# A change to a kernel

A Trainium2 kernel in raw Bass. Each change is traced through the code before it is run; then its result is given, and at the end why.

## The inputs

From the reference program:

~~~python
D_MODEL = 1024
BATCH = 1
SEQ = 256
DEPTH = 2
HEAD_DIM = 64
DSA_HEADS = 4
DSA_TOPK = 256
IDX_HEADS = 8
IDX_DIM = 32
FOX_HEADS = 6
NSA_HEADS = 6
NSA_KV_GROUPS = 2
NSA_HPG = NSA_HEADS // NSA_KV_GROUPS
NSA_CMP_LEN = 32
NSA_CMP_STRIDE = 16
NSA_SEL_BLOCK = 64
NSA_SEL_N = 16
NSA_WINDOW = 512
NSA_Q_BLOCK = 64
Q_BLOCK = 128
ROPE_THETA = 10000.0
LN_EPS = 1e-5
ALPHA = (2.0 * DEPTH) ** 0.25
BETA = (8.0 * DEPTH) ** -0.25
DSA_W = DSA_HEADS * HEAD_DIM
FOX_W = FOX_HEADS * HEAD_DIM
NSA_W = NSA_HEADS * HEAD_DIM
NSA_KV_W = NSA_KV_GROUPS * HEAD_DIM
MIX_W = DSA_W + FOX_W + NSA_W
IN_WIDTH = sum(w for _, w in IN_SPLITS)
MIX_WIDTH = D_MODEL
CONV_WIDTH = MIX_WIDTH // 2
CONV_GROUPS = 4
CONV_WIN = 31
DN_WIDTH = MIX_WIDTH - CONV_WIDTH
DN_HEADS = 4
DN_HEAD_DIM = DN_WIDTH // DN_HEADS
SHORT_CONV = 4
CHUNK = 64
D_FF_DENSE = 2816
N_EXPERTS = 8
TOP_K = 2
D_FF_EXPERT = 3584
N_DENSE = (DEPTH + 1) // 2
N_MOE = DEPTH // 2
DEEPNORM_ALPHA = (2 * DEPTH) ** 0.25
def setup_inputs(seed=0):
    out = dict(first_inputs(seed))
    for name, value in second_inputs(seed + 1).items():
        if name != "x":
            out[name + "_2"] = value
    return out
def setup_inputs(seed=0):
    import zlib
    import numpy as np
    out = dict(_drawn_inputs(seed))
    spreads = {}
    factors = {'b_ada': 8.0,
     'cmp_pe': 8.0,
     'ln_g': 2.718,
     'ln_b': 2.946,
     'conv_dw_b_2': 5.875,
     'conv_ln_g_2': 5.596,
     'conv_ln_b_2': 7.428,
     'out_norm_g_2': 8.0}
    for name, (base, spread) in spreads.items():
        noise = np.random.default_rng([zlib.crc32(name.encode()), seed]).standard_normal(out[name].shape)
        drawn = base * np.exp(spread * noise) if base else spread * noise
        out[name] = __import__('jax').numpy.asarray(drawn.astype(out[name].dtype))
    for name, factor in factors.items():
        out[name] = (out[name] * factor).astype(out[name].dtype)
    return out
~~~

## The kernel

This version passes the check below. Parts that the changes do not touch are left out, as marked.

~~~python
import math
from contextlib import ExitStack
import numpy as np
import concourse.bass as bass
from concourse import mybir
P = 128
D = 1024
T = 256
NT = T // P
KD = D // P
DEPTH = 2
HD = 64
DSA_HEADS, FOX_HEADS, NSA_HEADS, NSA_GROUPS = 4, 6, 6, 2
# ... lines 14 to 23 left out
NEG = -1e30
TAKEN = -3e38
# ... lines 26 to 61 left out
def constants():
    r = np.arange(P)
    row, col = r[:, None], r[None, :]
    parts, later = {}, {}
    parts["ident"] = (row == col).astype(np.float32)
    parts["causal"] = np.where(col <= row, 0.0, NEG).astype(np.float32)
    later["tri_le"] = (row <= col).astype(np.float32)
    later["tri_lt"] = (row < col).astype(np.float32)
    parts["ones"] = np.ones((P, P), np.float32)
# ... lines 71 to 86 left out
    for i in range(NT):
        t = i * P + r
        cm[:, i] = np.where(cend[None, :] <= t[:, None], 0.0, NEG)[:, None, :]
# ... lines 90 to 96 left out
    later["iota"] = np.broadcast_to(r[None, :], (P, P)).astype(np.float32)
# ... lines 98 to 103 left out
    at = {}
# ... lines 105 to 116 left out
        self.bank, self.fill, self.free_before, self.free_after = bank, fill, free_before, free_after
class Jobs:
    def __init__(self):
        self.fills, self.frees, self.of = [0] * 8, [0] * 8, {}
    def add(self, name, bank, frees=1):
        self.fills[bank] += 1
        before = self.frees[bank]
        self.frees[bank] += frees
        self.of[name] = Job(bank, self.fills[bank], before, self.frees[bank])
    def __getitem__(self, name):
        return self.of[name]
def attention_groups():
    out = []
    for kind in ("fox", "cmp", "win", "slc", "dsa"):
# ... lines 131 to 138 left out
GROUPS = attention_groups()
# ... lines 140 to 143 left out
MIX_COL = {"dsa": 0, "fox": 256, "cmp": 640, "win": 640, "slc": 640}
# ... lines 145 to 148 left out
ROPE_AT = {r[0]: n for n, r in enumerate(ROPES)}
# ... lines 150 to 152 left out
def plan_first(jobs, l):
    def add(name, bank, frees=1):
        jobs.add((l, name), bank, frees)
# ... lines 156 to 162 left out
    add("fv0", 2); add("fv1", 3); add("ff", 4)
# ... lines 164 to 191 left out
LAST_USE = {"ada0": "ada0", "ada1": "ada1", "ada2": "ada2", "ada3": "ada3", "ada4": "gb0", "ada5": "gb1",
            "idx_q": "ikw", "dsa_q": "dkv", "fox_v": "ff", "fox_q": "fq2", "fox_k": "fk2", "nsa_q": "nq2",
# ... lines 194 to 204 left out
def plan_mixer(jobs, m):
    def add(name, bank, frees=1):
        jobs.add(("mix", m, name), bank, frees)
# ... lines 208 to 211 left out
    for n, name in enumerate(("k01", "k23", "q01", "q23", "v01", "v23")):
# ... lines 213 to 235 left out
    def add(name, bank, frees=1):
        jobs.add(("ffn", 0, name), bank, frees)
# ... lines 238 to 245 left out
    def add(name, bank, frees=1):
        jobs.add(("moe", 0, name), bank, frees)
# ... lines 248 to 254 left out
def build(nc, A, out_dram):
# ... lines 256 to 307 left out
    ctx = ExitStack()
    with ctx:
        def sb(name, shape, dtype=fp32):
            return place[0].enter_context(nc.sbuf_tensor(name, shape, dtype))
        place = [ctx]
        semaphores = {}
        def S(name):
            if name not in semaphores:
                semaphores[name] = ctx.enter_context(nc.semaphore(name))
            return semaphores[name]
        shared = ExitStack()
        place[0] = shared
        ring = sb("ring", [P, RING, SLOT])
        uT = sb("uT", [P, KD, T])
        shared.close()
        place[0] = ctx
        ring_r = sb("ring_r", [P, RING, SLOT], fp32r)
        uT_r = sb("uT_r", [P, KD, T], fp32r)
        const, const2 = sb("const", [P, NCONST]), sb("const2", [P, NCONST2])
        x = sb("x", [P, NT, D])
        rows = sb("rows", [P, P])
        vecs = sb("vecs", [P, P])
        lng, lnb = sb("lng", [P, D]), sb("lnb", [P, D])
        lnst = sb("lnst", [P, NT, 2, 6])
        lnmv = sb("lnmv", [P, NT, 4])
        router_w = sb("router_w", [P, KD, NE])
        items = sb("items", [P, 4 * NE + 1], mybir.dt.int32)
        first = ExitStack()
        place[0] = first
        perow = sb("perow", [P, HD])
        pe_sb = sb("pe_sb", [P, DEPTH, 2, CMP_LEN])
        w2 = sb("w2", [HD, DEPTH, 2, HD])
        b_f = sb("b_f", [FOX_HEADS, DEPTH])
        gate1p = sb("gate1p", [P, D])
        adac = sb("adac", [P, 16])
        raw = {n: sb(f"raw_{n}", [P, k, T]) for n, k, _, _ in ROPES}
        rope_t2 = sb("rope_t2", [P, 2, 2 * T])
        rot = {n: sb(f"rot_{n}", [P, k, T]) for n, k, _, _ in ROPES}
        ksS, kwS = sb("ksS", [P, T]), sb("kwS", [P, T])
        iw = sb("iw", [P, NT, IDX_HEADS])
        dv = sb("dv", [P, NT, HD])
# ... lines 349 to 355 stand in the diff
        chrep = sb("chrep", [HD, NSA_GROUPS, NSA_HPG, NCMP])
        kcT = sb("kcT", [P, NSA_GROUPS, NCMP])
        vblk = sb("vblk", [NHC, NSA_HEADS, HD])
# ... lines 359 to 365 stand in the diff
        cmp_s = sb("cmp_s", [P, NT, NSA_HEADS, NCMP])
        otmp = sb("otmp", [P, NSA_HEADS * HD])
        stat = sb("stat", [P, 4, 4, 8])
        first.close()
        second = ExitStack()
        place[0] = second
        wba = sb("wba", [P, KD, 2 * DH])
        cvrow = sb("cvrow", [P, 2, P])
        cvec = sb("cvec", [P, 2, P])
        decay_in = sb("decay_in", [P, 2, DH])
        ong = sb("ong", [P, DK])
        hpad = sb("hpad", [P, 4, T + CONV_WIN - 1])
        cacc = sb("cacc", [P, 4, T])
        sig = sb("sig", [P, 4, T])
        cn = sig[:, :, :].rearrange("p f t -> p (f t)").rearrange("p (i n) -> p i n", i=NT)
        ptap = sb("ptap", [P, 2, T])
        qkvpad = sb("qkvpad", [P, 12, T + SHORT - 1])
        over = qkvpad[:, :, :].rearrange("p f t -> p (f t)")
        Lw, LT, attn = (over[:, 1024 * n:1024 * n + 1024].rearrange("p (i n) -> p i n", i=NT) for n in range(3))
        qkv = sb("qkv", [P, 12, T])
        sq = sb("sq", [P, 8, T])
        X, XT = (sq[:, 4 * n:4 * n + 4, :].rearrange("p f t -> p (f t)").rearrange("p (i n) -> p i n", i=NT) for n in range(2))
        sz = sb("sz", [P, NT, 512])
        ktok = sb("ktok", [P, NT, 512])
        vnew = ktok
        kT = sb("kT", [P, DH, T])
        vb = sb("vb", [P, NT, 512])
        kdec = sb("kdec", [P, 512])
# ... lines 394 to 406 left out
        second.close()
        third = ExitStack()
        place[0] = third
# ... lines 410 to 414 left out
        third.close()
        fourth = ExitStack()
        place[0] = fourth
# ... lines 418 to 433 left out
        fourth.close()
        place[0] = ctx
        bank = [ctx.enter_context(nc.psum_tensor(f"bank{b}", [P, 512], fp32)) for b in range(8)]
        def C(name, n=P):
            a, b = CONST_AT[name]
            return (const2 if name in CONST2 else const)[0:n, a:b]
# ... lines 440 to 477 left out
            def link(ins):
                count[0] += 1
                ins.then_inc(sem, 1)
                eng.wait_ge(sem, count[0])
# ... lines 482 to 486 left out
        def _(sp):
# ... lines 488 to 511 left out
            for n, (name, k, width, src) in enumerate(loads):
# ... lines 513 to 517 left out
                for q, piece in enumerate(src):
# ... lines 519 to 525 left out
                if name[-1] == "k":
# ... lines 527 to 532 left out
                    for r, w in enumerate(("conv_dw_b_2", "conv_ln_g_2", "conv_ln_b_2")):
# ... lines 534 to 569 left out
        def _(pe):
# ... lines 571 to 587 left out
            def feats(l, job, *parts):
                j = jobs[l, job]
                b = take(pe, j)
                for n, (name, c0, width) in enumerate(parts):
# ... lines 592 to 602 left out
            nc.tensor.transpose(bank[6][:, 0:40], rows[0:40, :], C("ident", 40)[:, 0:40]).then_inc(S("vecs_T"), 1)
            pe.wait_ge(S("small_loaded"), 48)
            nc.tensor.transpose(bank[5][0:HD, 0:P], perow[:, :], C("ident")).then_inc(S("pe_T"), 1)
            pe.wait_ge(S("vecs_ready"), 1)
            pe.wait_ge(S("pe_ready"), 2)
            def shift_scale(l, q):
# ... lines 609 to 612 left out
                for m in range(4):
                    last = mm(b[:, m:m + 1], w[:, 0, m * P:(m + 1) * P], C("ones")[:, 0:1], start=True, stop=True)
# ... lines 615 to 617 left out
            for l in range(DEPTH):
# ... lines 619 to 622 left out
                for m in range(4):
                    j = jobs[l, f"xT{m}"]
                    b = take(pe, j)
                    for kk in range(2):
                        for i in range(NT):
                            last = nc.tensor.transpose(b[:, kk * T + i * P:kk * T + (i + 1) * P],
                                                       x[:, i, (2 * m + kk) * P:(2 * m + kk + 1) * P], C("ident"))
# ... lines 630 to 648 left out
                for i in range(NT):
                    j = jobs[l, f"fv{i}"]
                    done(tok(take(pe, j), l, "fox_v", 0, FOX_HEADS * HD, i, 0), j)
                feats(l, "ff", ("fox_f", 0, FOX_HEADS))
# ... lines 653 to 655 left out
                for n, (i, heads) in enumerate(ISCORES):
                    j = jobs[l, f"is{n}"]
                    b = take(pe, j)
                    keys = (i + 1) * P
                    for m, h in enumerate(heads):
                        r = slice(IDX_DIM * (h % 4), IDX_DIM * (h % 4 + 1))
                        last = mm(b[:, m * keys:(m + 1) * keys], rot["iq"][r, h // 4, i * P:(i + 1) * P],
                                  rot["ik"][r, 0, 0:keys], start=True, stop=True)
# ... lines 664 to 676 left out
                for i in range(NT):
                    for m, name in enumerate(("nsa_vs", "nsa_vw")):
# ... lines 679 to 703 left out
                            last = mm(b[:, :], uT[:, k, i * P:(i + 1) * P], w[:, k, :], start=(k == 0), stop=(k == KD - 1))
                        done(last, j)
                j = jobs[l, "ckv"]
                b = take(pe, j)
                pe.wait_ge(S("ch_ready"), l + 1)
                mm(b[0:HD, 0:30], w2[:, l, 0, :], ch[:, 2, 0, :], start=True, stop=True)
                done(mm(b[0:NHC, HD:2 * HD], chrep[:, :, :, :], w2[:, l, 1, :], start=True, stop=True), j)
                def ada_gate(c):
                    j = jobs[l, f"gb{c}"]
                    b = take(pe, j)
                    pe.wait_ge(S("ada_summed"), 4 + 2 * l + c + 1)
                    w = weights(pe, (l, f"ada{4 + c}"))
                    done(mm(b[:, :], C("ones"), w[:, 0, :], start=True, stop=True), j)
                def head_qk(kind, h):
                    r = slice(HD * (h % 2), HD * (h % 2 + 1))
                    if kind == "dsa":
                        return rot["dq"][r, h // 2, :], rot["dk"][r, 0, :]
                    if kind == "fox":
                        return fq[r, h // 2, :], fk[r, h // 2, :]
                    g = h // NSA_HPG
                    if kind == "cmp":
                        src = raw["nq01"][r, h // 2, :] if h < 4 else raw["nq2"][r, 0, :]
                        return src, kcT[r, g, :]
                    q = rot["nq01"][r, h // 2, :] if h < 4 else rot["nq2"][r, 0, :]
                    straight, swapped = (rot["ks"][:, 0, :], ksS) if kind == "slc" else (rot["kw"][:, 0, :], kwS)
                    return q, (straight if g == h % 2 else swapped)[r, :]
                def scores(n):
                    kind, i, heads, keys = GROUPS[n]
                    j = jobs[l, f"S{n}"]
# ... lines 733 to 738 stand in the diff
                        copied(pe, jobs[l, "ckv"])
                        copied(pe, jobs[l, "vsw"])
                        copied(pe, jobs[l, "dkv"])
                        pe.wait_ge(S("rope_done"), NR * (l + 1))
                    if kind == "dsa" and heads[0] == 0:
                        pe.wait_ge(S("sel_ready"), NT * l + i + 1)
                    first = [True]
                    def add(o, w, m):
                        ins = mm(o, w, m, start=first[0], stop=False, skip_group_check=True)
                        first[0] = False
                        return ins
                    def head(m):
                        q, k = head_qk(kind, heads[m])
# ... lines 752 to 759 stand in the diff
                    view = b[:, 0:nh * keys].rearrange("p (h s) -> p h s", h=nh)
                    if kind == "cmp":
# ... lines 762 to 770 stand in the diff
                            last = head(m)
                    done(last, j)
                def transposes(n):
                    kind, i, heads, keys = GROUPS[n]
                    j = jobs[l, f"T{n}"]
                    b = take(pe, j)
                    if kind == "cmp":
                        pe.wait_ge(S("cmp_p_ready"), NT * l + i + 1)
                    else:
                        copied(pe, jobs[l, f"S{n}"])
                    if kind == "cmp":
                        last = nc.tensor.transpose(b[0:NHC, 0:P], p_sb[:, n % 2, 0:NHC], C("ident"))
                    else:
                        for c in range(len(heads) * keys // P):
                            last = nc.tensor.transpose(b[:, c * P:(c + 1) * P], p_sb[:, n % 2, c * P:(c + 1) * P], C("ident"))
                    done(last, j)
                def outputs(n):
                    kind, i, heads, keys = GROUPS[n]
                    j = jobs[l, f"O{n}"]
                    b = take(pe, j)
                    copied(pe, jobs[l, f"T{n}"])
                    if kind == "cmp":
                        last = mm(b[:, 0:NSA_HEADS * HD], pT[0:NHC, n % 2, 0:P], vblk[:, :, :], start=True, stop=True)
                    else:
                        nk = keys // P
                        for m, h in enumerate(heads):
                            for c in range(nk):
                                if kind == "dsa":
                                    v = dv[:, c, :]
                                elif kind == "fox":
# ... lines 801 to 818 left out
                for i in range(NT):
                    pe.wait_ge(S("mix_ready"), NT * l + i + 1)
                    for half in range(2):
                        j = jobs[l, f"yT{i}{half}"]
                        b = take(pe, j)
                        for kk in range(4):
                            k = 4 * half + kk
                            last = nc.tensor.transpose(b[:, kk * P:(kk + 1) * P], mix[:, i, k * P:(k + 1) * P], C("ident"))
# ... lines 827 to 837 left out
            def transpose_x(key, q, wait_copies=True):
                banks = [take(pe, jobs[(*key, f"xT{m}")]) for m in range(4)]
                for i in range(NT):
                    pe.wait_ge(S("x_ready"), NT * (q - 1) + i + 1)
                    for m in range(4):
                        for kk in range(2):
                            last = nc.tensor.transpose(banks[m][:, kk * T + i * P:kk * T + (i + 1) * P],
                                                       x[:, i, (2 * m + kk) * P:(2 * m + kk + 1) * P], C("ident"))
# ... lines 846 to 854 left out
            def transposes4(b, src):
                for h in range(4):
                    last = nc.tensor.transpose(b[:, h * P:(h + 1) * P], src(h), C("ident"))
                return last
            pe.wait_ge(S("const2_loaded"), 16)
            def mixer(m):
# ... lines 861 to 881 left out
                nc.tensor.transpose(b[:, 0:n0], cvrow[0:n0, 0, :], C("ident", n0)[:, 0:n0])
                done(nc.tensor.transpose(b[:, P:P + n1], cvrow[0:n1, 1, :], C("ident", n1)[:, 0:n1]), j)
# ... lines 884 to 901 left out
                for i in range(NT):
                    mm(b[:, DH * i:DH * i + DH], C("tri_le"), sm["g"][:, i, 0:DH], start=True, stop=True)
                    last = mm(b[:, 8 + DH * i:8 + DH * i + DH], C("ones"), sm["g"][:, i, 0:DH], start=True, stop=True)
                done(last, j)
                for i in range(NT):
                    j = J(f"dm{i}")
                    b = take(pe, j)
                    for h in range(DH):
                        mm(b[:, hs_(h)], sm["g"][:, i, h:h + 1].broadcast_to([P, P]), C("tri_le"), start=(h == 0), stop=False,
                           skip_group_check=True)
                    done(mm(b[:, :].rearrange("p (h c) -> p h c", h=DH), C("ident"),
                            C("causal").unsqueeze(1).broadcast_to([P, DH, P]), start=False, stop=True, skip_group_check=True), j)
# ... lines 914 to 916 left out
                for i in range(NT):
                    for f in range(8):
                        last = mm(b[:, 8 * i + f:8 * i + f + 1], sq[:, f, tile(i)], C("ones")[:, 0:1], start=True, stop=True)
# ... lines 920 to 1016 left out
            def dense():
                J = lambda name: jobs["ffn", 0, name]
                transpose_x(("ffn", 0), DEPTH + 1, wait_copies=False)
                for n in range(NFF):
                    hi, lo = ff_parts(n)
                    for side, name in enumerate("gu"):
# ... lines 1023 to 1036 left out
                def down(n, tokens):
                    hi, lo = ff_parts(NFF + n)
                    rows_in = loads[load_at["ffn", 0, f"down{n}"]][1]
                    for kk in range(rows_in):
# ... lines 1041 to 1043 left out
                        for i in tokens:
                            for step, (a, w) in enumerate(((h_hi, hi), (h_hi, lo), (h_lo, hi))):
# ... lines 1046 to 1066 left out
            def turn_picks():
                for i in range(NT):
                    last = nc.tensor.transpose(bank[6][:, i * P:(i + 1) * P], pickc[:, i, :], C("ident"))
                last.then_inc(S("picks_full"), 1)
            def experts():
# ... lines 1072 to 1084 left out
                for to, w in ((NE, "tri_lt"), (2 * NE, "ones")):
                    mm(b[:, to:to + NE], C("ones"), chosen[:, 0, :], start=True, stop=False)
# ... lines 1087 to 1095 left out
                def turn_hidden(n, q):
# ... lines 1097 to 1099 left out
                    for f in range(4):
                        last = nc.tensor.transpose(bank[4 + q % 2][:, f * P:(f + 1) * P], ht[:, q % 2, f * P:(f + 1) * P], C("ident"))
# ... lines 1102 to 1151 left out
        def _(act):
# ... lines 1153 to 1165 left out
            for l in range(DEPTH):
# ... lines 1167 to 1187 left out
                for i in range(NT):
                    j = jobs[l, f"fv{i}"]
                    free(copy(fv[:, i, :], filled(act, j)[:, 0:FOX_HEADS * HD]), j)
                copied(act, jobs[l, "ff"])
                link(go(ff[:, 1, :], ff[:, 0, :], ACT.Abs))
                link(go(ff[:, 2, :], ff[:, 1, :], ACT.Exp, scale=-1.0))
                go(ff[:, 1, :], ff[:, 2, :], ACT.Ln, bias=1.0).then_inc(S("log1p_ready"), 1)
# ... lines 1195 to 1227 left out
                for n, (kind, i, heads, keys) in enumerate(GROUPS):
# ... lines 1229 to 1243 left out
                    for m in range(len(heads)):
                        last = go(p_sb[:, n % 2, m * keys:(m + 1) * keys], b[:, m * keys:(m + 1) * keys], ACT.Exp,
# ... lines 1246 to 1256 left out
            def mixer(m):
# ... lines 1258 to 1274 left out
                for n, name in enumerate(QKV):
# ... lines 1276 to 1385 left out
                go(long[:, 0, 0:1], gates[:, 0, 0:1], ACT.Silu).then_inc(S("silu_table"), 1)
                act.wait_ge(S("items_ready"), 1)
                nitems = act.value_load(items[0:1, 4 * NE:4 * NE + 1], min_val=NE, max_val=2 * NE - 1)
                act.wait_ge(S("x_ready"), NT * (NORMS - 1))
                with act.Fori(0, nitems) as n:
                    for p in range(NPIECE):
                        act.wait_ge(piece_loaded[p % MOE_RING], n * (16 * NPIECE // MOE_RING) + 16 * (p // MOE_RING + 1))
                        copy(piece_hi(p), piece_raw(p)).then_inc(S("hi_ready"), 1)
                        if p == 2:
                            act.wait_ge(S("picks_full"), n + 1)
                            copy(pickT[:, :, :], bank[6][:, 0:NT * P].rearrange("p (i s) -> p i s", i=NT)).then_inc(S("picks_copied"), 1)
                        q = (p - 4) // 4
                        if p % 4 == 0 and 0 <= q < NQ:
                            act.wait_ge(S("piece_used"), n * NPIECE + (4 * q + 2))
                            go(hse[:, q % 2, :], bank[2 * (q % 2)][:, :], ACT.Silu).then_inc(S("gate_silu"), 1)
                        q = (p - 10) // 4
                        if p % 4 == 2 and 0 <= q < NQ:
                            act.wait_ge(S("hidden_turned"), n * NQ + (q + 1))
                            copy(he_hi[:, 4 * q:4 * q + 4, :], bank[4 + q % 2][:, :].rearrange("p (f s) -> p f s", f=4))\
                                .then_inc(S("he_hi_ready"), 1)
                    act.wait_ge(S("piece_used"), n * NPIECE + NPIECE)
                    copy(ye[:, 0:512], bank[6][:, :])
                    copy(ye[:, 512:D], bank[7][:, :]).then_inc(S("ye_copied"), 1)
                norm_scale(NORMS - 1)
            mixer(0)
            dense()
            mixer(1)
            experts()
        @block.gpsimd
# ... lines 1415 to 1420 stand in the diff
                    if NR * l + n >= 2:
                        pool.wait_ge(S("rope_done"), NR * l + n - 1)
                    nc.gpsimd.tensor_tensor(rope_t2[0:r, n % 2, 0:tiles * T].rearrange("p (a t) -> p a t", a=tiles),
                                            raw[name][0:r, :, :], C(f"cos{dim}", r).unsqueeze(1).broadcast_to([r, tiles, T]),
                                            ALU.mult).then_inc(S("cos_half"), 1)
                for step in range(4 * KD if l + 1 < DEPTH else 0):
                    q, k = step // KD, step % KD
                    pool.wait_ge(S("ada_scaled"), step + 1)
                    if k:
                        w = ring[:, load_at[l + 1, f"ada{q}"] % RING, :].rearrange("p (k n) -> p k n", k=KD)
                        ins = nc.gpsimd.tensor_tensor(w[:, 0, :], w[:, 0, :], w[:, k, :], ALU.add)
                        if k < KD - 1:
                            link(ins)
                        else:
                            ins.then_inc(S("ada_next"), 1)
            def mixer(m):
                J = lambda name: jobs["mix", m, name]
                pool.wait_ge(S("x_ready"), NT * (DEPTH + 2 * m))
                nc.gpsimd.memset(eps_col[:, :], RMS_EPS)
                nc.gpsimd.memset(hpad[:, :, 0:CONV_WIN - 1], 0.0)
                nc.gpsimd.memset(qkvpad[:, :, 0:SHORT - 1], 0.0).then_inc(S("pads_ready"), 1)
                f = 3
                copied(pool, J("vw"))
                pool.wait_ge(S("pads_ready"), m + 1)
                copied(pool, J("c_val23"))
                acc = cacc[:, f, :]
                link(nc.gpsimd.tensor_scalar(acc, hpad[:, f, 0:T], cvec[:, 0, f:f + 1], cvec[:, 1, 48 + f:49 + f],
                                             ALU.mult, ALU.add))
                for t in range(1, CONV_WIN):
# ... lines 1450 to 1455 left out
                for s in range(1, LEVELS):
                    a = CONST_AT["levels"][0] + s * P
                    for i in range(NT):
# ... lines 1459 to 1462 left out
                        nc.gpsimd.tensor_tensor(NsT[:, i, :].rearrange("p (h c) -> p h c", h=DH),
                                                LT[:, i, :].rearrange("p (h c) -> p h c", h=DH),
                                                const2[:, a:a + P].unsqueeze(1).broadcast_to([P, DH, P]),
# ... lines 1466 to 1470 left out
        def _(dve):
            link = chain(dve, S("dve_chain"))
            tt, ts, stt = nc.vector.tensor_tensor, nc.vector.tensor_scalar, nc.vector.scalar_tensor_tensor
            def free(ins, j):
                ins.then_inc(bank_free[j.bank], 1)
            def rope(l, name):
# ... lines 1477 to 1481 left out
                free(tt(rope_t1[0:r, n % 2, 0:w].rearrange("p (a t) -> p a t", a=tiles),
                        b[0:r, 0:w].rearrange("p (a t) -> p a t", a=tiles),
                        C(f"sin{dim}", r).unsqueeze(1).broadcast_to([r, tiles, T]), ALU.mult), j)
# ... lines 1485 to 1498 left out
            def norm(q, i, z):
                link(nc.vector.bn_aggr(lnmv[:, i, 0:2], lnst[:, i, :, :]))
                ts(lnmv[:, i, 1:2], lnmv[:, i, 1:2], LN_EPS, None, ALU.add).then_inc(S("var_ready"), 1)
                dve.wait_ge(S("norm_rows"), 32 * (q + 1))
                link(stt(x[:, i, :], z[:, i, :], lnmv[:, i, 0:1], lng[:, :], ALU.subtract, ALU.mult))
                dve.wait_ge(S("std_ready"), NT * q + i + 1)
                link(nc.vector.reciprocal(lnmv[:, i, 3:4], lnmv[:, i, 2:3]))
                stt(x[:, i, :], x[:, i, :], lnmv[:, i, 3:4], lnb[:, :], ALU.mult, ALU.add).then_inc(S("x_ready"), 1)
            def half_stats(i, c, z):
                link(nc.vector.bn_stats(lnst[:, i, c, :], z[:, i, 512 * c:512 * c + 512]))
            def residual(q, key, name, z):
                for i in range(NT):
                    for c in range(2):
# ... lines 1512 to 1514 left out
                        free(stt(z[:, i, cs], x[:, i, cs], ALPHA, b[:, :], ALU.mult, ALU.add), j)
# ... lines 1516 to 1524 left out
            def shift_scale(l, q):
# ... lines 1526 to 1528 left out
                free(stt(adac[:, part], b[:, 0:4], 0.0 if q < 2 else 1.0, vec_bada(l)[:, part], ALU.add, ALU.add), j)
            def ada_step(l, q, k):
                w = weights(dve, (l, f"ada{q}"))
                if k == 0:
                    link(ts(w[:, 0, :], w[:, 0, :], vec_c(0), None, ALU.mult))
                    return
                ins = stt(w[:, 0, :], w[:, k, :], vec_c(k), w[:, 0, :], ALU.mult, ALU.add)
                if k < KD - 1:
                    link(ins)
                else:
                    ins.then_inc(S("ada_summed"), 1)
            for q in range(4):
                for k in range(KD):
                    ada_step(0, q, k)
            for q in range(4):
                shift_scale(0, q)
            for l in range(DEPTH):
                for q in range(4):
                    copied(dve, jobs[l, f"ada{q}"])
                for m in (0, 2):
                    j = jobs[l, f"xT{m}"]
                    b = filled(dve, j)
                    for k in (2 * m, 2 * m + 1):
                        last = ts(uT[:, k, :], b[:, (k % 2) * T:(k % 2 + 1) * T], adac[:, 8 + k:9 + k], adac[:, k:k + 1],
                                  ALU.mult, ALU.add)
                    free(last, j)
                rope(l, "iq")
                rope(l, "ik")
                j = jobs[l, "ff"]
                b = filled(dve, j)
                free(ts(ff[:, 0, :], b[0:FOX_HEADS, 0:T], b_f[:, l:l + 1], None, ALU.add), j)
                rope(l, "dq")
# ... lines 1561 to 1569 stand in the diff
                    keys = (i + 1) * P
                    for m, h in enumerate(heads):
                        r = relu[:, n % 2, m * keys:(m + 1) * keys]
                        acc = isc[:, i, 0:keys]
                        if h == 0:
                            ins = ts(acc, r, iw[:, i, h:h + 1], None, ALU.mult)
                        else:
                            ins = stt(acc, r, iw[:, i, h:h + 1], acc, ALU.mult, ALU.add)
                        if m < len(heads) - 1:
                            link(ins)
                    ins.then_inc(S("isc_steps"), 1)
                    dve.wait_ge(S("isc_steps"), NIS * l + n + 1)
                rope(l, "nq01")
                j = jobs[l, "kcvc"]
                b = filled(dve, j)
                for v in range(2):
                    for g in range(NSA_GROUPS):
                        rows_g = slice(HD * g, HD * g + HD)
                        taps = b[rows_g, v * T:(v + 1) * T].rearrange("p (c r) -> p r c", r=CMP_STRIDE)
                        for par in range(2):
                            for hi in range(2):
                                last = tt(blk[HD * par:HD * par + HD, v, 8 * hi:8 * hi + 8, g, :],
                                          taps[:, par:CMP_STRIDE:2, hi:hi + NCMP],
                                          pe_sb[rows_g, l, v, CMP_STRIDE * hi + par:CMP_STRIDE * (hi + 1):2]
                                          .unsqueeze(2).broadcast_to([HD, 8, NCMP]), ALU.add)
                free(last, j)
                rope(l, "nq2")
                rope(l, "ks")
                j = jobs[l, "ch"]
                b = filled(dve, j)
                dve.wait_ge(S("ch_exp"), l + 1)
                link(ts(ch[:, 1, :, :], ch[:, 0, :, :], 1.0, None, ALU.add))
                link(nc.vector.reciprocal(ch[:, 0, :, :], ch[:, 1, :, :]))
                free(tt(ch[:, 2, :, :], b[0:HD, 0:60].rearrange("p (v c) -> p v c", v=2), ch[:, 0, :, :], ALU.mult), j)
                copied(dve, j)
                nc.vector.tensor_copy(chrep[:, :, :, :], ch[:, 2, 1, :].rearrange("p (g c) -> p g c", g=2)
                                      .unsqueeze(2).broadcast_to([HD, NSA_GROUPS, NSA_HPG, NCMP])).then_inc(S("ch_ready"), 1)
                rope(l, "kw")
                copied(dve, jobs[l, "kwg"])
                link(ts(sgate[:, :, :], sgate[:, :, :], 1.0, None, ALU.add))
                link(nc.vector.reciprocal(sgate[:, :, :], sgate[:, :, :]))
                for i in range(NT):
                    keys = (i + 1) * P
                    link(tt(isc[:, i, keys - P:keys], isc[:, i, keys - P:keys], C("causal"), ALU.add))
                    cur, nxt = isc, isw
                    for k in range(TOPK // 8):
# ... lines 1616 to 1623 stand in the diff
                free(tt(vblk[:, :, :], b[0:NHC, HD:2 * HD].unsqueeze(1).broadcast_to([NHC, NSA_HEADS, HD]),
                        C("cmp_block", NHC).rearrange("p (h d) -> p h d", h=NSA_HEADS), ALU.mult), j)
                dve.wait_ge(S("gate_bias"), 16 * (l + 1))
                def gate(c):
                    j = jobs[l, f"gb{c}"]
                    b = filled(dve, j)
                    gc = gate1p[:, 512 * c:512 * c + 512]
                    free(stt(gc, b[:, :], 1.0, gc, ALU.add, ALU.add), j)
                def row_max(n):
                    kind, i, heads, keys = GROUPS[n]
                    j = jobs[l, f"S{n}"]
                    b = filled(dve, j)
                    nh = len(heads)
                    nmax = stat[:, n % 4, 0, 0:nh]
                    view = b[:, 0:nh * keys].rearrange("p (h s) -> p h s", h=nh)
                    ins = nc.vector.tensor_reduce(nmax, view, AX, ALU.max, negate=True)
                    ins.then_inc(S("max_ready"), 1)
                    if kind == "cmp":
                        dve.wait_ge(S("max_ready"), NG * l + n + 1)
                        free(tt(cmp_s[:, i, :, :], view, nmax.unsqueeze(2).broadcast_to([P, nh, keys]), ALU.add), j)
                def copy_pT(n):
                    kind, i, heads, keys = GROUPS[n]
                    j = jobs[l, f"T{n}"]
                    b = filled(dve, j)
                    if kind == "cmp":
                        dve.wait_ge(S("cmp_p_ready"), NT * l + i + 1)
                        link(nc.vector.tensor_reduce(stat[:, n % 4, 1, 0:NSA_HEADS],
                                                     p_sb[:, n % 2, 0:NHC].rearrange("p (h c) -> p h c", h=NSA_HEADS), AX, ALU.add))
                        free(nc.vector.tensor_copy(pT[0:NHC, n % 2, 0:P], b[0:NHC, 0:P]), j)
                    else:
                        w = len(heads) * keys
                        free(nc.vector.tensor_copy(pT[:, n % 2, 0:w], b[:, 0:w]), j)
                def mixed(n):
                    kind, i, heads, keys = GROUPS[n]
                    j = jobs[l, f"O{n}"]
                    nh = len(heads)
                    rinv, cf = stat[:, n % 4, 2, 0:nh], stat[:, n % 4, 3, 0:nh]
                    if kind in ("dsa", "fox"):
                        link(nc.vector.reciprocal(cf, stat[:, n % 4, 1, 0:nh]))
                    else:
                        link(nc.vector.reciprocal(rinv, stat[:, n % 4, 1, 0:nh]))
                        g0 = GATE_OF[kind] * NSA_HEADS + heads[0]
                        g = sgate[:, i, g0:g0 + nh]
                        if kind == "cmp":
                            v0 = CONST_AT["cmp_valid"][0] + i
                            link(stt(cf, rinv, const[:, v0:v0 + 1], g, ALU.mult, ALU.mult))
# ... lines 1670 to 1672 left out
                    o = b[:, 0:nh * HD].rearrange("p (h d) -> p h d", h=nh)
                    c0 = MIX_COL[kind] + heads[0] * HD
                    dst = mix[:, i, c0:c0 + nh * HD]
                    by = cf.unsqueeze(2).broadcast_to([P, nh, HD])
                    if kind in ("win", "slc"):
                        tmp = otmp[:, 0:nh * HD]
                        free(tt(tmp.rearrange("p (h d) -> p h d", h=nh), o, by, ALU.mult), j)
                        copied(dve, j)
                        link(tt(dst, dst, tmp, ALU.add))
                    else:
                        free(tt(dst.rearrange("p (h d) -> p h d", h=nh), o, by, ALU.mult), j)
# ... lines 1684 to 1705 left out
                for i in range(NT):
                    for c in range(2):
# ... lines 1708 to 1712 left out
                        link(stt(mix[:, i, cs], x[:, i, cs], ALPHA, mix[:, i, cs], ALU.mult, ALU.add))
# ... lines 1714 to 1721 left out
            def mixer(m):
# ... lines 1723 to 1726 left out
                per_head = lambda a: a.unsqueeze(2).broadcast_to([P, DH, P])
                all_heads = lambda a: a.unsqueeze(1).broadcast_to([P, DH, P])
# ... lines 1729 to 1744 left out
                tt(sm["z"][:, :, 0:DH], sm["logit"][:, :, DH:2 * DH], decay_in[:, 1, :].unsqueeze(1).broadcast_to([P, NT, DH]),
# ... lines 1746 to 1751 left out
                def taps(n):
                    for t in range(taken[0], min(taken[0] + n, CONV_WIN)):
                        for f in range(3):
                            src, w = hpad[:, f, t:t + T], cvec[:, 0, 4 * t + f:4 * t + f + 1]
                            if t == 0:
                                ins = ts(cacc[:, f, :], src, w, cvec[:, 1, 48 + f:49 + f], ALU.mult, ALU.add)
                            else:
                                ins = stt(cacc[:, f, :], src, w, cacc[:, f, :], ALU.mult, ALU.add)
# ... lines 1760 to 1765 left out
                for n, name in enumerate(QKV):
                    for half in range(2):
                        copied(dve, J(f"{name}{2 * half}{2 * half + 1}"))
                        for t in range(SHORT):
                            for f in range(4 * n + 2 * half, 4 * n + 2 * half + 2):
                                w = 12 * t + QKV_CHUNK[name] + f - 4 * n
                                src, tap = qkvpad[:, f, t:t + T], cvec[:, 1, w:w + 1]
                                if t == 0:
                                    ins = ts(qkv[:, f, :], src, tap, None, ALU.mult)
                                else:
                                    ins = stt(qkv[:, f, :], src, tap, qkv[:, f, :], ALU.mult, ALU.add)
# ... lines 1777 to 1781 left out
                link(ts(sm["eb"][:, :, 0:DH], sm["eb"][:, :, 0:DH], 1.0, None, ALU.add))
                link(nc.vector.reciprocal(sm["beta"][:, :, 0:DH], sm["eb"][:, :, 0:DH]))
                link(stt(sm["soft"][:, :, 0:DH], sm["z"][:, :, 0:DH], 0.0, sm["zl"][:, :, 0:DH], ALU.max, ALU.add))
                tt(sm["g"][:, :, 0:DH], sm["soft"][:, :, 0:DH], sm["ea"][:, 0:1, 0:DH].broadcast_to([P, NT, DH]), ALU.mult)\
# ... lines 1786 to 1788 left out
                link(ts(sm["ncum"][:, :, 0:DH], b[:, 0:8].rearrange("p (i h) -> p i h", i=NT), -1.0, None, ALU.mult))
                free(tt(sm["rest"][:, 0, 0:DH], b[:, 8:12], sm["ncum"][:, 0, 0:DH], ALU.add), j)
                j = J("ss")
                free(ts(sm["ss"][:, :, :], filled(dve, j)[:, 0:16].rearrange("p (i n) -> p i n", i=NT), L2_EPS, None, ALU.add), j)
# ... lines 1793 to 1798 left out
                link(ts(sm["rq"][:, :, 0:DH], sm["rnorm"][:, :, DH:], DK ** -0.5, None, ALU.mult))
# ... lines 1800 to 1807 left out
                link(stt(sm["nbe"][:, 1, 0:DH], sm["beta"][:, 1, 0:DH], -1.0, sm["coef"][:, 1, 0:DH], ALU.mult, ALU.mult))
                for i in range(NT):
# ... lines 1810 to 1812 left out
                    for h in range(DH):
                        last = stt(Lw[:, i, hs_(h)], b[:, hs_(h)], sm["beta"][:, i, h:h + 1], decay[:, i, hs_(h)], ALU.mult, ALU.mult)
# ... lines 1815 to 1820 left out
                for i in range(NT):
                    copied(dve, J(f"A{i}"))
                    link(tt(by_head(X[:, i, :]), by_head(Lw[:, i, :]), all_heads(C("level0")), ALU.mult))
                    link(tt(by_head(X[:, i, :]), by_head(X[:, i, :]), all_heads(C("ident")), ALU.add))
                    copied(dve, J(f"LT{i}"))
                    link(tt(by_head(XT[:, i, :]), by_head(LT[:, i, :]), all_heads(const2[:, lv:lv + P]), ALU.mult))
                    tt(by_head(XT[:, i, :]), by_head(XT[:, i, :]), all_heads(C("ident")), ALU.add).then_inc(S("x_first"), 1)
                dve.wait_ge(S("x_first"), NT * (m + 1))
                for s in range(1, LEVELS):
                    if s == 1:
                        for i in range(NT):
# ... lines 1832 to 1834 left out
                            ts(cmv[:, i, 1:2], cmv[:, i, 1:2], LN_EPS, None, ALU.add).then_inc(S("cvar_ready"), 1)
                    if s == 2:
                        for i in range(NT):
# ... lines 1838 to 1841 left out
                            free(ts(cn[:, i, :], b[:, :], cmv[:, i, 0:1], cmv[:, i, 3:4], ALU.subtract, ALU.mult), j)
# ... lines 1843 to 1853 left out
                for h in range(DH):
                    last = stt(vb[:, 1, hs_(h)], b[:, hs_(h)], sm["nbe"][:, 1, h:h + 1], vb[:, 1, hs_(h)], ALU.mult, ALU.add)
# ... lines 1856 to 1878 left out
            def dense():
                J = lambda name: jobs["ffn", 0, name]
                def split_lo(m):
# ... lines 1882 to 1884 left out
                    for half in range(2):
                        part = slice(half * k, (half + 1) * k)
                        dve.wait_ge(S("ff_hi_ready"), 2 * m + half + 1)
                        tt(lo[:, part, :], w[:, part, :], hi[:, part, :].bitcast(fp32), ALU.subtract).then_inc(S("ff_split"), 1)
                split_lo(0)
                for m in range(4):
# ... lines 1891 to 1894 left out
                    free(tt(u_lo[:, part, :], b, u_hi[:, part, :].bitcast(fp32), ALU.subtract), j)
                split_lo(1)
                for n in range(NFF):
# ... lines 1898 to 1904 left out
                    tt(h_lo[:, part, :], h.rearrange("p (f t) -> p f t", f=2), h_hi[:, part, :].bitcast(fp32), ALU.subtract)\
# ... lines 1906 to 1909 left out
            def experts():
# ... lines 1911 to 1919 left out
                for i in range(NT):
                    for n in range(2):
                        last = ts(hot[:, n, i, :], C("iota")[:, 0:NE], best_f[:, i, n:n + 1], None, ALU.is_equal)
                link(last)
                tt(chosen[:, :, :], hot[:, 0, :, :], hot[:, 1, :, :], ALU.add).then_inc(S("chosen_ready"), 1)
                tt(gates[:, :, 0], best[:, :, 1], best[:, :, 0], ALU.subtract).then_inc(S("gap_ready"), 1)
                dve.wait_ge(S("gap_exp"), 1)
                link(ts(gates[:, :, 3], gates[:, :, 1], 1.0, None, ALU.add))
                link(nc.vector.reciprocal(gates[:, :, 2], gates[:, :, 3]))
                link(tt(gates[:, :, 3], gates[:, :, 1], gates[:, :, 2], ALU.mult))
                for i in range(NT):
                    link(ts(comb[:, i, 0:NE], hot[:, 0, i, :], gates[:, i, 2:3], None, ALU.mult))
                    link(stt(comb[:, i, 0:NE], hot[:, 1, i, :], gates[:, i, 3:4], comb[:, i, 0:NE], ALU.mult, ALU.add))
                link(nc.vector.tensor_copy(comb[:, :, NE:], comb[:, :, 0:NE]))
                dve.wait_ge(S("chosen_ready"), 1)
                link(ts(places[:, :, 0:NE], chosen[:, :, :], FAR, -FAR, ALU.mult, ALU.add))
# ... lines 1936 to 1938 left out
                link(ts(places[:, :, NE:], places[:, :, 0:NE], -float(P), None, ALU.add))
# ... lines 1940 to 1942 left out
                link(ts(long[:, 1, :], long[:, 0, :], float(P), None, ALU.is_gt))
# ... lines 1944 to 1946 left out
                link(ts(item_f[:, 4 * NE:4 * NE + 1], item_f[:, 4 * NE:4 * NE + 1], float(NE), None, ALU.add))
# ... lines 1948 to 1950 left out
                link(ts(item_f[:, 3 * NE:4 * NE], long[:, 3, :], float(NE), 0.0, ALU.subtract, ALU.max))
                nc.vector.tensor_copy(items[:, :], item_f[:, :]).then_inc(S("items_ready"), 1)
                dve.wait_ge(S("items_ready"), 1)
                def pick_tokens(n):
                    c = dve.value_load(items[0:1, bass.ds(n, 1)], min_val=0, max_val=2 * NE - 1)
                    for i in range(NT):
                        ts(pick[:, i, :], C("iota"), places[:, i, bass.ds(c, 1)], None, ALU.is_equal)
                        last = ts(pickc[:, i, :], C("iota"), places[:, i, bass.ds(c, 1)], comb[:, i, bass.ds(c, 1)],
                                  ALU.is_equal, ALU.mult)
                    last.then_inc(S("picked"), 1)
                def evacuate(count):
                    for half in range(2):
# ... lines 1963 to 1967 left out
                        tt(lo, b, hi.bitcast(fp32), ALU.subtract).then_inc(S("xe_ready"), 1)
                pick_tokens(0)
                for i in range(NT):
                    for c in range(2):
                        cs = slice(512 * c, 512 * c + 512)
                        ts(total[:, i, cs], x[:, i, cs], ALPHA, None, ALU.mult).then_inc(S("acc_added"), 1)
                evacuate(0)
                nitems = dve.value_load(items[0:1, 4 * NE:4 * NE + 1], min_val=NE, max_val=2 * NE - 1)
                with dve.Fori(0, nitems) as n:
                    for p in range(NPIECE):
                        dve.wait_ge(S("hi_ready"), n * NPIECE + (p + 1))
                        tt(piece_lo(p), piece_raw(p), piece_hi(p).bitcast(fp32), ALU.subtract).then_inc(S("lo_ready"), 1)
# ... lines 1980 to 1988 left out
                        if p % 4 == 3 and 0 <= q < NQ:
                            dve.wait_ge(S("he_hi_ready"), n * NQ + (q + 1))
                            part = slice(4 * q, 4 * q + 4)
                            tt(he_lo[:, part, :], bank[4 + q % 2][:, :].rearrange("p (f s) -> p f s", f=4),
                               he_hi[:, part, :].bitcast(fp32), ALU.subtract).then_inc(S("he_ready"), 1)
# ... lines 1994 to 2031 left out
~~~

## The check

Each version is built for the chip and then run in the instruction-level simulator with its race detector on. The run must end, and the outputs must be finite and agree with the reference within bounds. A version can fail by a data race, a semaphore race, a deadlock, NaN or inf, wrong values, a read of memory that it has not written, or a refusal by the build. The simulator fills memory that was never written with NaN and refuses most reads of bytes that still belong to an earlier tile.

## Change 1, to the kernel above

~~~diff
--- before.py
+++ after.py
@@ -349,7 +349,10 @@
         fq, fk = sb("fq", [P, 3, T]), sb("fk", [P, 3, T])
         fv = sb("fv", [P, NT, FOX_HEADS * HD])
         vsw = sb("vsw", [P, NT, 2, P])
-        ff = sb("ff", [FOX_HEADS, 5, T])
+        ff = sb("ff", [FOX_HEADS, 3, T])
+        ident_r, causal_r = sb("ident_r", [P, P], fp32r), sb("causal_r", [P, P], fp32r)
+        ff_r = sb("ff_r", [32 + FOX_HEADS, T], fp32r)
+        pairs_r = sb("pairs_r", [32 + FOX_HEADS, FOX_HEADS], fp32r)
         sgate = sb("sgate", [P, NT, 18])
         blk = sb("blk", [P, 2, CMP_LEN // 2, NSA_GROUPS, NCMP])
         ch = sb("ch", [HD, 3, 2, NSA_GROUPS * NCMP])
@@ -359,7 +362,12 @@
         sg = sb("sg", [P, NT, D])
         mix = sb("mix", [P, NT, D])
         isc = sb("isc", [P, NT, T])
+        selected = ExitStack()
+        place[0] = selected
         isw = sb("isw", [P, NT, T])
+        selected.close()
+        place[0] = first
+        select_r = sb("select_r", [P, NT, T], fp32r)
         m8 = sb("m8", [P, NT, 8])
         p_sb, pT = sb("p_sb", [P, 2, 512]), sb("pT", [P, 2, 512])
         relu, rope_t1 = p_sb, pT
@@ -733,6 +741,7 @@
                     b = take(pe, j)
                     nh = len(heads)
                     if n == 0:
+                        pe.wait_ge(S("masks_ready"), 1)
                         for need in ("fq01", "fq2", "fk01", "fk2", "fv0", "fv1"):
                             copied(pe, jobs[l, need])
                         pe.wait_ge(S("fox_ready"), l + 1)
@@ -752,8 +761,7 @@
                         return add(b[:, m * keys:(m + 1) * keys], q[:, i * P:(i + 1) * P], k[:, 0:keys])
                     for m, h in enumerate(heads):
                         if kind == "fox":
-                            add(b[:, m * keys:(m + 1) * keys], C("ident", FOX_HEADS)[:, h:h + 1].broadcast_to([FOX_HEADS, P]),
-                                ff[:, 4, 0:keys])
+                            add(b[:, m * keys:(m + 1) * keys], pairs_r[:, h:h + 1].broadcast_to([32 + FOX_HEADS, P]), ff_r[:, 0:keys])
                         if h % 2 == 0:
                             upper = head(m)
                     upper.then_inc(S("upper_heads"), 1)
@@ -762,9 +770,9 @@
                         m0 = CONST_AT["cmp_mask"][0] + i * NHC
                         last = add(b[:, 0:NHC], C("ident"), const[:, m0:m0 + NHC])
                     elif kind == "dsa":
-                        last = add(view, C("ident"), isw[:, i, 0:keys].unsqueeze(1).broadcast_to([P, nh, keys]))
+                        last = add(view, ident_r[:, :], select_r[:, i, 0:keys].unsqueeze(1).broadcast_to([P, nh, keys]))
                     else:
-                        last = add(view[:, :, keys - P:keys], C("ident"), C("causal").unsqueeze(1).broadcast_to([P, nh, P]))
+                        last = add(view[:, :, keys - P:keys], ident_r[:, :], causal_r[:, :].unsqueeze(1).broadcast_to([P, nh, P]))
                     pe.wait_ge(S("upper_heads"), NG * l + n + 1)
                     for m, h in enumerate(heads):
                         if h % 2:
@@ -1415,6 +1423,13 @@
         def _(pool):
             link = chain(pool, S("pool_chain"))
             pool.wait_ge(S("const_loaded"), 16)
+            link(nc.gpsimd.tensor_copy(ident_r[:, :], C("ident")))
+            link(nc.gpsimd.tensor_copy(causal_r[:, :], C("causal")))
+            link(nc.gpsimd.memset(ff_r[:, :].bitcast(fp32), 0.0))
+            link(nc.gpsimd.memset(pairs_r[:, :].bitcast(fp32), 0.0))
+            link(nc.gpsimd.tensor_copy(pairs_r[0:FOX_HEADS, :], C("ident", FOX_HEADS)[:, 0:FOX_HEADS]))
+            nc.gpsimd.tensor_copy(pairs_r[32:32 + FOX_HEADS, :], C("ident", FOX_HEADS)[:, 0:FOX_HEADS]).then_inc(S("masks_ready"), 1)
+            pool.wait_ge(S("masks_ready"), 1)
             for l in range(DEPTH):
                 for n, (name, tiles, r, dim) in enumerate(ROPES):
                     copied(pool, jobs[l, PROJECTED[name]])
@@ -1561,9 +1576,13 @@
                 rope(l, "dk")
                 copied(dve, jobs[l, "ff"])
                 dve.wait_ge(S("log1p_ready"), l + 1)
-                link(stt(ff[:, 3, :], ff[:, 0, :], 0.0, ff[:, 1, :], ALU.min, ALU.subtract))
-                nc.vector.tensor_tensor_scan(ff[:, 4, :], C("ones", FOX_HEADS)[:, 0:1].broadcast_to([FOX_HEADS, T]),
-                                             ff[:, 3, :], 0.0, ALU.mult, ALU.subtract).then_inc(S("fox_ready"), 1)
+                link(stt(ff[:, 0, :], ff[:, 0, :], 0.0, ff[:, 1, :], ALU.min, ALU.subtract))
+                nc.vector.tensor_tensor_scan(ff[:, 2, :], C("ones", FOX_HEADS)[:, 0:1].broadcast_to([FOX_HEADS, T]),
+                                             ff[:, 0, :], 0.0, ALU.mult, ALU.subtract).then_inc(S("fox_sum"), 1)
+                dve.wait_ge(S("fox_sum"), l + 1)
+                dve.wait_ge(S("masks_ready"), 1)
+                link(nc.vector.tensor_copy(ff_r[0:FOX_HEADS, :], ff[:, 2, :]))
+                tt(ff_r[32:32 + FOX_HEADS, :], ff[:, 2, :], ff_r[0:FOX_HEADS, :].bitcast(fp32), ALU.subtract).then_inc(S("fox_ready"), 1)
                 copied(dve, jobs[l, "ikw"])
                 for n, (i, heads) in enumerate(ISCORES):
                     copied(dve, jobs[l, f"is{n}"])
@@ -1616,8 +1635,9 @@
                         link(nc.vector.max(m8[:, i, :], cur[:, i, 0:keys]))
                         link(nc.vector.match_replace(nxt[:, i, 0:keys], m8[:, i, :], cur[:, i, 0:keys], TAKEN))
                         cur, nxt = nxt, cur
-                    link(ts(isw[:, i, 0:keys], cur[:, i, 0:keys], TAKEN / 2, NEG, ALU.is_gt, ALU.mult))
-                    tt(isw[:, i, keys - P:keys], isw[:, i, keys - P:keys], C("causal"), ALU.add).then_inc(S("sel_ready"), 1)
+                    link(ts(select_r[:, i, 0:keys], cur[:, i, 0:keys], TAKEN / 2, NEG, ALU.is_gt, ALU.mult))
+                    edge = select_r[:, i, keys - P:keys]
+                    tt(edge, edge.bitcast(fp32), C("causal"), ALU.add).then_inc(S("sel_ready"), 1)
                 j = jobs[l, "ckv"]
                 b = filled(dve, j)
                 dve.wait_ge(bank_free[j.bank], j.free_before + 1)
~~~

### Trace

**1. The diff in order.**
- Buffers: `ff` shrinks from five T rows to three. New fp32r buffers are `ident_r` [128,128], `causal_r` [128,128], `ff_r` [38,256] and `pairs_r` [38,6].
- `isw` is allocated in a nested stack that closes at once, then `select_r` [128,2,256] fp32r is allocated in `first`.
- PE, group 0 of each layer: a new wait `masks_ready` >= 1.
- PE, fox bias: `pairs_r` times `ff_r` (K = 38) replaces ident times `ff[:, 4]` (K = 6).
- PE, masks: dsa uses `ident_r` and `select_r`; fox, win and slc use `ident_r` and `causal_r`.
- Pool: six setup instructions before the layer loop, with one increment of `masks_ready`.
- DVE, fox: `ff` rows 0 and 2 are reused, there is a new `fox_sum`, and a high/low split goes into `ff_r`.
- DVE, selection: the mask is written to `select_r`.

**2. Space and aliasing.** Per partition `ff` gives back 2 x 1024 = 2048 bytes. The additions are 512 + 512 + 1024 + 24 = 2072 bytes, so growth is 24 bytes before any padding. `select_r` takes 2 x 256 x 4 = 2048 bytes, the same as `isw`, and starts where `isw` started because `selected.close()` freed it just before. This is the shape used for `ring` and `ring_r`. `place[0] = first` is restored before `select_r`, so `m8`, `p_sb` and the rest still follow it. The total of `first` cannot be formed, but the growth is small.

Does the later region `second`, which overlaps these bytes, damage the masks? PE reads them only in the attention groups of layers 0 and 1. The printed Pool writes of `second` follow `pool.wait_ge(S("x_ready"), NT * (DEPTH + 2 * m))`, which for m = 0 is 4, after both layers' norms. SP's loads into `second` are left out.

**3. Pool setup.** `const_loaded` >= 16 precedes the copies. `ident` and `causal` are in `parts`, not `later`, so they are in the first constant tensor. The order is: `ident_r`, `causal_r`, memset `ff_r`, memset `pairs_r`, copy into `pairs_r[0:6]`, copy into `pairs_r[32:38]`. The first five use `link`, which increments the chain and waits for it.

Could the copy to partitions 32..37 be overtaken by the memset? The Q7 cores are not ordered against each other by program order (the Trainium skill's GPSIMD Engine Reference), but the link after the memset waits on its completion. The last copy carries `masks_ready`, and everything before it was waited for. A reader that sees 1 therefore sees all six.

The last copy reads partitions 0..5 and writes 32..37, both legal quadrant starts. The Trainium skill does not say that a Pool copy may not change its start partition. No PSUM is touched.

**4. Contents and coverage.** `pairs_r` row r has a one in column r for r = 0..5, row 32+r likewise, and rows 6..31 are zero. `ff_r` rows 6..31 are zero by the memset, so the K = 38 product reads no unwritten byte. Column h picks `ff_r[h]` + `ff_r[32+h]`, which is high plus low. The broadcast of column h to 128 stationary columns gives every query the same key bias, as the old line did.

**5. DVE fox chain, layer 0.** `copied(dve, ff)` and `log1p_ready` >= 1 come first. ACT's sequence was Abs row 0 to row 1 (linked), Exp row 1 to row 2 (linked), then Ln row 2 to row 1, which increments `log1p_ready`. All ACT accesses to rows 0, 1 and 2 are finished.

Then `stt` writes row 0 in place as min(row 0, 0) - row 1; this is elementwise and linked. The scan reads row 0 and writes row 2, incrementing `fox_sum` to 1. DVE waits for `l + 1` = 1. It also waits for `masks_ready`, so the Pool memset of `ff_r` cannot land later than the DVE writes.

The copy to `ff_r[0:6]` is linked. The `tt` reads row 2 and `ff_r[0:6]`, both starting in quadrant 0, so it is not the two-quadrant SBUF pair that the Trainium skill warns of in VectorE: DVE Perf Modes. The output starts at 32. It increments `fox_ready`.

**6. Reuse in layer 1.** Question: can ACT's Exp overwrite row 2 while layer 0's `tt` still reads it? ACT first waits for layer 1's `ff` bank copy. That stands behind layer 0's attention, and PE's group 0 waited for `fox_ready` >= 1, the increment on that same `tt`. Closed. PE's layer 0 reads of `ff_r` finish before layer 0's scores are evacuated, and DVE rewrites `ff_r` after layer 1's `ff` projection. `fox_sum` reaches 2 and the wait is for 2. No printed reader of `ff[:, 3]` or `ff[:, 4]` remains.

**7. Selection.** The loop runs `TOPK // 8` passes. With `TOPK` = 64 that is 8, an even number, so `cur` is `isc` and `select_r` overwrites the `isw` bytes that the last match_replace read, after its link. With an odd count the write would be in place at equal addresses, also elementwise.

For i = 0, keys = 128, columns 0..127 are written and PE reads `0:keys`. For i = 1, 256 columns are written. The edge add runs after a link, reads through `bitcast(fp32)` and increments `sel_ready`. PE waits for `NT * l + i + 1` at `heads[0] == 0`. The next layer's writes to `isw` come after this layer's mixed output, as that layer's inputs depend on it.

**8. PE order and banks.** Is `masks_ready` waited for before every use? Group 0 is fox with n = 0, and all later groups follow on PE. Pool reaches its increment without waiting on PE, so no cycle forms.

In a fox group the K = 38 bias rounds up to rows 0..63, the same half as the even heads. The 128-row mask keeps its geometry. The odd heads still come after `upper_heads`, which keeps the two half-array row tiles from sharing the bank at once. The first `add` has start and clears the whole bank's bits; every later one has start false, so heads not yet written are overwritten once and then added to. This does not depend on operand dtype.

**9. Dtype pairs and numbers.** Each changed matmul has both operands fp32r; cmp stays all fp32 with `C("ident")`. The output counts are 128, 256 or multiples, all even. Ones and zeros are exact, and -1e30 or -2e30 after rounding still sends exp to 0. The cumulative sum keeps high plus rounded low, far inside ordinary bounds. The mask adds a zero for allowed keys, so scores do not change.

One exposure remains. `ff_r` and `pairs_r` receive memsets through `.bitcast(fp32)`, and rows 6..31 have no other writer. A build rule that every fp32r matmul operand be written as fp32r would object. The Trainium skill does not state such a rule, and the verdict cannot rest on it. The zero-step fp32r stationary operand is a second form without a stated rule.

**10. Weighing.** No data race, count error or unwritten read follows from the printed lines. The remaining danger is a refusal by the build over the bitcast memset or the broadcast fp32r weight, followed by a hidden early load into the shifted overlay. The riskiest new access is PE's read of `ff_r`, written by Pool and by DVE in two quadrants. It is closed by DVE's `dve.wait_ge(S("masks_ready"), 1)` and by the `fox_ready` increment on the last write. The forecast is that the version passes.

Verdict before the run: it passes the check (chance of passing: 77 in 100).

### Result

The version failed with a data race.

~~~text
PsumBankConflict: PSUM bank conflict (core 0): PE WRITE(bank1) and the earlier PE WRITE(bank1) both use PSUM bank 1, partitions 0-31, and nothing orders them: the earlier instruction is PE instruction #391 and engine PE is only synchronized with PE instructions through #390. PSUM collision: two Tensor Engine matmuls from different row tiles (stationary operands at SBUF partitions 0 and 64, tiling mode 64x128) write the same PSUM bank quadrant (partitions 0-127 and 0-127) without ordering. The PE array runs different row tiles of one tiling mode concurrently; on trn2 this is NRT error 1004 (PSUM_COLLISION) at 4 or more fp32 columns per matmul and silently wrong sums at 1-2 columns.
Prior Instruction I-1153 :  PE Matmult out=[dt.float32@bank1_set+256:[[512, 128], [1, 128]]] in=[dt.float32r@ff_r_set:[[256, 38], [1, 128]], dt.float32r@pairs_r_set+5:[[6, 38], [0, 128]]] start_tensor_calc=False stop_tensor_calc=False tile_size=(64, 128) tile_position=(0, 0) 
Current Instruction I-1156 :  PE Matmult wait:S[upper_heads]>=2 out=[dt.float32@bank1_set:[[512, 128], [1, 128]]] in=[dt.float32@fk_set+49408:[[768, 64], [1, 128]], dt.float32@fq_set+49408:[[768, 64], [1, 128]]] start_tensor_calc=False stop_tensor_calc=False tile_size=(64, 128) tile_position=(64, 0) 
~~~

## Trying a fix

The prior write, I-1153, reads `pairs_r_set+5` and writes `bank1_set+256`: the bias of head 5, third in its group. The current write, I-1156, is the upper-row half of head 3: `fq_set+49408` is 64 x 768 + 256. That group runs bias 3, bias 4, head 4, bias 5, but `upper` is head 4, PE #390, so waiting for `upper_heads` leaves bias 5, #391, uncovered. With K = 6 the bias used a 32-row tile, another tiling mode. The change's K = 38 makes it (64, 128), the mode of the odd heads, which may run beside it. Any fox group ending in an odd head has the gap. The increment can stand on the last low-row matmul; assigning `upper` to each bias supplies this while keeping the order and the high/low split.

~~~diff
--- before.py
+++ after.py
@@ -762,5 +762,5 @@
                     for m, h in enumerate(heads):
                         if kind == "fox":
-                            add(b[:, m * keys:(m + 1) * keys], pairs_r[:, h:h + 1].broadcast_to([32 + FOX_HEADS, P]), ff_r[:, 0:keys])
+                            upper = add(b[:, m * keys:(m + 1) * keys], pairs_r[:, h:h + 1].broadcast_to([32 + FOX_HEADS, P]), ff_r[:, 0:keys])
                         if h % 2 == 0:
                             upper = head(m)
~~~

After the patch the increment sits on head 5's bias in the failing group, and on the last even head where that comes last, so the odd heads wait for every 64-row matmul at row 0. Each group still increments `upper_heads` once, and its count, start flags and space do not change. What remains is a fault the early stop hid, such as an overlay hazard on `select_r` or numerical error; neither looks likely from the printed lines. Chance of passing: 88 in 100.

The patched version passed the check.

The run confirms that putting the increment on the last low-row matmul satisfies the detector; the patched version was not run on a chip. The patch cures the fault and gives up no part of the change; the odd heads now wait for a trailing bias too, as they must. "With K = 6 the bias used a 32-row tile" is likely, not printed. The body of `attention_groups` is left out too: heads 3 and 5 and their slots follow from the message's offsets, and head 4 between them is inferred. The increment could instead ride on the mask's `last`, untested.

## Why change 1 failed

The deciding rule is the message's: different row tiles of one tiling mode that write one bank quadrant need ordering. The PSUM page supports it and measured error 1004 for such pairs. What protected these lines before was likely the smaller tile of the K = 6 bias, in another mode than the 64-row heads. Here a 128-row causal matmul stands between the two; whether it separates them on a chip was not run.

The trace in hindsight. Step 8 went wrong. It found the deciding geometry, "the K = 38 bias rounds up to rows 0..63, the same half as the even heads", then closed with "The odd heads still come after `upper_heads`". It assumed that the wait covers every low-half matmul and never asked which instruction carries the increment.

Writing out the issue order of one group whose last head is odd would have answered that. Step 10 repeated the error when it said that no data race follows from the printed lines and named PE's read of `ff_r` as the riskiest new access, when it was the bias matmul's write to the PSUM bank.

Step 8 should also have compared tile sizes before and after the change. The byte count in step 2 (2072 - 2048 = 24) holds, and the doubts of step 9 about the bitcast memsets and the broadcast weight were not met: the patched version keeps both and passes.

To carry over. When a change puts a matmul in the same tiling mode as matmuls of another row tile that write the same PSUM bank and quadrant, list these matmuls in issue order. Check that the later row tile waits, directly or through another engine that itself waited, for a semaphore increment that sits on the last matmul of the earlier one or on a later PE matmul, or that an explicit drain on PE stands between them.
